# A change to a kernel

A Trainium2 kernel in Tile. Each change is traced through the code before it is run; then its result is given, and at the end why.

## The inputs

From the reference program:

~~~python
D_MODEL = 1024
BATCH = 1
SEQ = 1024
DEPTH = 2
BRANCH_W = D_MODEL // 2
N_BRANCHES = 3
POOL_WINDOWS = (2, 4, 8, 16)
POOL_GROUPS = 4
POOL_GROUP_W = BRANCH_W // POOL_GROUPS
RET_HEADS = 4
RET_HEAD_DIM = BRANCH_W // RET_HEADS
RET_CHUNK = 128
ROPE_BASE = 10000.0
RWKV_HEAD_DIM = 64
RWKV_HEADS = BRANCH_W // RWKV_HEAD_DIM
RWKV_W_LORA = 64
RWKV_A_LORA = 64
RWKV_SHIFT_W = 3 * BRANCH_W + RWKV_W_LORA + RWKV_A_LORA
IN_SPLIT_SIZES = (BRANCH_W, BRANCH_W, BRANCH_W, BRANCH_W, BRANCH_W, BRANCH_W,
                  RWKV_SHIFT_W, BRANCH_W, N_BRANCHES * D_MODEL)
D_IN = sum(IN_SPLIT_SIZES)
NORM_EPS = 1e-6
RET_NORM_EPS = 1e-5
RWKV_NORM_EPS = 64e-5
kernel_name = "hybrid_pool_retention_rwkv7_gated_parallel"
_drawn_inputs = setup_inputs
def setup_inputs(seed: int = 0) -> dict:
    key = jax.random.key(seed)
    ks = jax.random.split(key, 24)
    L, D, W = DEPTH, D_MODEL, BRANCH_W
    nrm = jax.random.normal
    f32 = jnp.float32
    return {
        "x": nrm(ks[0], (BATCH, SEQ, D), f32),
        "c": nrm(ks[1], (BATCH, D), f32),
        "positions": jnp.broadcast_to(jnp.arange(SEQ, dtype=jnp.int32), (BATCH, SEQ)),
        "norm_g": 1.0 + 0.05 * nrm(ks[2], (L, D), f32),
        "w_ada": 0.5 * D ** -0.5 * nrm(ks[3], (L, D, 3 * D), f32),
        "b_ada": 0.01 * nrm(ks[4], (L, 3 * D), f32),
        "w_in": D ** -0.5 * nrm(ks[5], (L, D, D_IN), f32),
        "pool_w": POOL_GROUP_W ** -0.5 * nrm(ks[6], (L, POOL_GROUPS, POOL_GROUP_W, POOL_GROUP_W), f32),
        "pool_scale": 1.0 + 0.1 * nrm(ks[7], (L, W), f32),
        "ret_norm_g": 1.0 + 0.05 * nrm(ks[8], (L, W), f32),
        "rwkv_shift_mu": jax.random.uniform(ks[9], (L, RWKV_SHIFT_W), f32),
        "rwkv_w0": jax.random.uniform(ks[10], (L, W), f32, -6.0, 1.0),
        "rwkv_w2": 0.5 * RWKV_W_LORA ** -0.5 * nrm(ks[11], (L, RWKV_W_LORA, W), f32),
        "rwkv_a0": 0.1 * nrm(ks[12], (L, W), f32),
        "rwkv_a2": 0.5 * RWKV_A_LORA ** -0.5 * nrm(ks[13], (L, RWKV_A_LORA, W), f32),
        "rwkv_k_k": 0.85 + 0.05 * nrm(ks[14], (L, W), f32),
        "rwkv_k_a": 1.0 + 0.05 * nrm(ks[15], (L, W), f32),
        "rwkv_r_k": 0.1 * nrm(ks[16], (L, RWKV_HEADS, RWKV_HEAD_DIM), f32),
        "rwkv_ln_w": 1.0 + 0.05 * nrm(ks[17], (L, W), f32),
        "rwkv_ln_b": 0.01 * nrm(ks[18], (L, W), f32),
        "w_branch": W ** -0.5 * nrm(ks[19], (L, N_BRANCHES, W, D), f32),
        "w_out": D ** -0.5 * nrm(ks[20], (L, D, D), f32),
        "final_g": 1.0 + 0.05 * nrm(ks[21], (D,), f32),
    }
def setup_inputs(seed=0):
    import zlib
    import numpy as np
    out = dict(_drawn_inputs(seed))
    spreads = {}
    factors = {'b_ada': 4.673,
     'pool_scale': 3.8,
     'ret_norm_g': 7.291,
     'rwkv_w2': 7.6,
     'rwkv_a0': 8.0,
     'rwkv_k_k': 4.199,
     'rwkv_k_a': 4.306,
     'rwkv_ln_w': 6.786,
     'rwkv_ln_b': 46.861}
    for name, (base, spread) in spreads.items():
        noise = np.random.default_rng([zlib.crc32(name.encode()), seed]).standard_normal(out[name].shape)
        drawn = base * np.exp(spread * noise) if base else spread * noise
        out[name] = __import__('jax').numpy.asarray(drawn.astype(out[name].dtype))
    for name, factor in factors.items():
        out[name] = (out[name] * factor).astype(out[name].dtype)
    return out
~~~

## The kernel

This version passes the check below. Parts that the changes do not touch are left out, as marked.

~~~python
import math
from collections import deque
from contextlib import ExitStack
import concourse.bass as bass
import concourse.tile as tile
from concourse import mybir
from concourse._compat import with_exitstack
F32 = mybir.dt.float32
F32R = mybir.dt.float32r
I32 = mybir.dt.int32
AF = mybir.ActivationFunctionType
ALU = mybir.AluOpType
PSUM = bass.MemoryType.PSUM
DRAM = bass.MemoryType.DRAM
P = 128
D = 1024
T = 1024
L = 2
W = 512
HF = 512
NKT = D // P
# ... lines 22 to 47 left out
def RW(h):
    return [("k", h), ("r", h), ("v", h)]
def RT(h):
    return [("rq", h), ("rk", h), ("rv", h), ("rg", h)]
def PL(g):
    return [("pu", g), ("pg", g)]
def GT(n, *ds):
    return [("gate", n, d) for d in ds]
def BR(n, *ds):
    return [("br", n, d) for d in ds]
ITEMS = [("lora",)]
for _i in range(4):
    ITEMS += RW(_i) + PL(_i) + RT(_i) + [("wg", _i)]
for _i in range(3):
    ITEMS += GT(_i, *range(8)) + BR(_i, 0, 2, 4, 6)
ITEMS += [("out", d) for d in range(8)]
ADA = []
_n = 0
SHIFT, SCALE = {}, {}
for _c, _k in ((0, 1), (1, 1), (2, 1), (3, 1), (4, 2), (6, 2)):
    _o = sum(len(a[1]) for a in ADA)
    for _i in range(_k):
        SCALE[_c + _i], SHIFT[_c + _i] = _o + _i, _o + _k + _i
    ADA.append((_c, [8 + _c + _i for _i in range(_k)] + [_c + _i for _i in range(_k)], _n))
    _n += 4 * _k
for _c in (16, 20):
# ... lines 74 to 79 stand in the diff
    cp = ctx.enter_context(tc.tile_pool(name="cp", bufs=1))
    hp_ = ctx.enter_context(tc.tile_pool(name="hb", bufs=32))
    wp = ctx.enter_context(tc.tile_pool(name="wp", bufs=2))
    gp = ctx.enter_context(tc.tile_pool(name="gp", bufs=1))
    rp = ctx.enter_context(tc.tile_pool(name="rp", bufs=4))
    tp = ctx.enter_context(tc.tile_pool(name="tp", bufs=4))
    sp = ctx.enter_context(tc.tile_pool(name="sp", bufs=2))
    ps_a = ctx.enter_context(tc.tile_pool(name="psa", bufs=3, space=PSUM))
    ps_m = ctx.enter_context(tc.tile_pool(name="psm", bufs=2, space=PSUM))
    ps_c = ctx.enter_context(tc.tile_pool(name="psc", bufs=1, space=PSUM))
    dp = ctx.enter_context(tc.tile_pool(name="dp", bufs=1, space=DRAM))
    uid = [0]
    def gtile(s):
        return gp.tile([P, 32 * P + 8], F32, tag="G", name=nm(s))
    pin = tc.keep_in_program_order
    def nm(s):
        uid[0] += 1
        return f"{s}_{uid[0]}"
    def slot(tag, n, w=HF):
        def f(s, dt=F32):
            return tp.tile([P, w], dt, tag=tag, name=nm(s), bufs=n)
        return f
    t_rk = slot("rk", 4)
    t_lt = slot("lt", 4)
    t_ri = slot("ri", 14)
    t_mi = slot("mi", 8, HF + 16)
    t_mo = slot("mo", 4, HF + 16)
    t_vp = slot("vp", 2)
    t_cs = slot("cs", 3)
    mi = lambda s: t_mi(s)[:, 0:HF]
    mo = lambda s: t_mo(s)[:, 0:HF]
    def mx(s):
        t = ps_m.tile([P, HF], F32, tag="mx", name=nm(s))
        if len(mxq) == 2:
            behind[t.name] = mxq.popleft()
        mxq.append(t.name)
# ... lines 116 to 121 left out
    def hb(s):
        return hp_.tile([P, HF], F32R, tag="hb", name=nm(s))
    def r8(s):
        return rp.tile([P, 2048], F32, tag="r8", name=nm(s))
# ... lines 126 to 135 left out
    for l in range(L):
        v = cp.tile([P, NVEC], F32, name=f"vec{l}")
        vec.append(v)
# ... lines 139 to 145 left out
    mod = [cp.tile([P, 24], F32, name=f"mod{l}") for l in range(L)]
    acoef = [cp.tile([P, 8], F32, name=f"acoef{l}") for l in range(L)]
    omu = [cp.tile([P, 13], F32, name=f"omu{l}") for l in range(L)]
    oka = [cp.tile([P, 4], F32, name=f"oka{l}") for l in range(L)]
# ... lines 150 to 168 left out
    def cond_act():
        cth = sp.tile([P, 8], F32, tag="mn", name=nm("cth"))
# ... lines 171 to 174 left out
    def ada_load(l, g, slot_, ws, n):
        for _ in range(n):
            w = slot_("wada")
            nc.sync.dma_start(out=w, in_=w_ada[l, ADA[g][2] + len(ws)])
            ws.append(w)
    def ada(l, g, slot_, gap=2200, acc_=t_lt, ws=None):
# ... lines 181 to 183 left out
        late = ws is None
        ws = [] if late else ws
        part = acc if late else mx("ada_ps")[:, 0:W_]
        for kt in range(NKT):
            i, o = divmod(kt * W_, HF)
            if late and o == 0:
                ada_load(l, g, slot_, ws, min(i + 2, 2 * n) - len(ws))
            w = ws[i][:, o : o + W_]
            if kt == 0:
                nc.vector.tensor_scalar_mul(part, w, cact[:, 0:1])
            else:
                nc.vector.scalar_tensor_tensor(
                    part if kt < NKT - 1 else acc, w, cact[:, kt : kt + 1], part, op0=ALU.mult, op1=ALU.add
                )
            yield gap
        if late:
            yield wait(acc)
        ps = mx("adaps")
        for m in range(n):
            mmul(ps[:, m : m + 1], acc[:, m * P : (m + 1) * P], ones)
        ada_end(l, g, ps)
        yield
    def ada_end(l, g, ps):
        c, cols, _ = ADA[g]
# ... lines 208 to 219 left out
    def run(gen):
        for _ in gen:
            pass
    rope_d = dp.tile([3, P, HF], F32, name="rope_d")
    def rope_tables():
        yield 15000
        MAGIC = 12582912.0
        TWO_PI = 2.0 * math.pi
        cw, left = [], TWO_PI
        for _ in range(3):
            e = 2.0 ** (math.frexp(left)[1] - 8)
            cw.append(math.floor(left / e) * e)
            left -= cw[-1]
        cw.append(left)
# ... lines 234 to 252 stand in the diff
            for a in (n, ang):
                nc.vector.tensor_scalar(a, a, PI_F, -PI_F, op0=ALU.min, op1=ALU.max)
            nc.scalar.activation(n[0:64, :], n[0:64, :], AF.Sin)
            nc.scalar.activation(n[64:128, :], ang[64:128, :], AF.Sin)
            for r in range(2):
                nc.sync.dma_start(out=rope_d[h, 64 * r : 64 * r + 64, :], in_=n[0:64, :])
            nc.sync.dma_start(out=rope_d[2, 64 * h : 64 * h + 64, :], in_=n[64:128, :])
# ... lines 260 to 265 stand in the diff
    due = {k: 0.0 for k in names}
    clock = [0.0]
    ET = mybir.EngineType
    idle_at = {ET.DVE: 0.0, ET.Activation: 0.0, ET.Pool: 0.0}
    ready = {}
    mxq = deque()
    behind = {}
    seen = [None]
    def cost(i, e, ins, outs):
        n = max(x.free_size() for x in ins + outs)
        if e == ET.Activation:
            return 215 + 0.75 * n + 90 * (len(ins) - 1)
        if e == ET.Pool:
            return 1100 if n <= 16 and len(ins) > 1 else 260 + 2.1 * n
# ... lines 280 to 286 left out
    def settle():
        if seen[0] is None:
            return
        insts = nc.cur_bb.bb.instructions
        for j in range(seen[0], len(insts)):
            i = insts[j]
            e = i.engine
            if e not in idle_at and e != ET.PE and e != ET.SP:
                continue
            ins, outs = (
                [b for b in (getattr(x, "bass_ap", None) for x in y) if b is not None] for y in (i.ins, i.outs)
            )
            if not outs:
                continue
            t = max([ready.get(x.tensor.name, 0.0) for x in ins] + [0.0])
            base = t if any(x.space == PSUM for x in ins) else clock[0]
            if e == ET.PE:
                t = clock[0] + 280
            elif e != ET.SP:
                c = cost(i, e, ins, outs)
                idle_at[e] = max(idle_at[e], base) + c
                t = max(t + c, idle_at[e]) + 80
                for x in ins:
                    if x.space == PSUM:
                        ready[x.tensor.name] = max(ready.get(x.tensor.name, 0.0), t)
            for x in outs:
                ready[x.tensor.name] = t
        seen[0] = len(insts)
    def await_(out, *ins):
        names = [x.tensor.name for x in ins] + [behind.pop(out.tensor.name, "")]
        clock[0] = max(clock[0], *(ready.get(n, 0.0) for n in names))
    def advance(k):
        q = lanes[k]
        if not q:
            return False
        settle()
        try:
            dt = next(q[0])
        except StopIteration:
            q.popleft()
            dt = 0.0
        due[k] = max(due[k], clock[0]) + (dt or 0.0)
        return True
    def wait(*aps, spare=0.0):
        settle()
        names = [x.tensor.name if hasattr(x, "tensor") else x.name for x in aps]
        t = max(ready.get(n, 0.0) for n in names) + spare
        if len(mxq) == 2:
            t = max(t, ready.get(mxq[0], 0.0) + 600)
        return max(0.0, t - clock[0])
    def pace(limit=900.0):
        settle()
        return max(0.0, idle_at[ET.DVE] - clock[0] - limit)
    def at(*aps):
        return clock[0] + wait(*aps)
    def until(t):
        return max(0.0, t - clock[0])
    def side(*gens):
        q = [[clock[0], g] for g in gens]
        while q:
            e = min(q, key=lambda e: e[0])
            if e[0] > clock[0]:
                yield e[0] - clock[0]
                continue
            settle()
            try:
                dt = next(e[1])
            except StopIteration:
                q.remove(e)
                continue
            e[0] = max(e[0], clock[0]) + (dt or 0.0)
    def pump():
        for k in names:
            while lanes[k] and due[k] <= clock[0] and advance(k):
                pass
    def drain(*ks):
        while any(lanes[k] for k in ks):
            for k in ks:
                if lanes[k]:
                    clock[0] = max(clock[0], due[k])
                    advance(k)
    def finish(k, task):
        while task in lanes[k]:
            clock[0] = max(clock[0], due[k])
            advance(k)
    def add(k, task):
        if not lanes[k]:
            due[k] = clock[0]
        lanes[k].append(task)
        return task
    def mmul(out, lhsT, rhs, start=True, stop=True, timed=False, **kw):
        n = rhs.free_size()
        fast = rhs.dtype == F32R
        settle()
        await_(out, *(() if timed else (lhsT, rhs)))
        m = lhsT.free_size()
        clock[0] += (n + 32) / 2.4 if fast else 2 * max(n, 1.6 * m - 92, m - 16) * 0.875
        return nc.tensor.matmul(out, lhsT=lhsT, rhs=rhs, start=start, stop=stop, **kw)
    def trans(out, in_, timed=False):
        settle()
        await_(out, *(() if timed else (in_,)))
        clock[0] += 109.0
        nc.tensor.transpose(out, in_, ident)
    prog = {}
    early = [set() for _ in range(L)]
    halves = [0] * L
    posts = {}
    gleft = [24] * L
    def kept(l):
        return l + 1 == L
    def out_order(l, part):
        return (2, 3, 0, 4, 5, 1, 6, 7) if kept(l) and part else range(8)
    keep_w = {}
    def plan():
        for l in range(L):
            yield from ((l, it) for it in plan_layer(l))
# ... lines 403 to 410 stand in the diff
                done += 1
                if done < 4:
                    yield from RW(done)
# ... lines 414 to 439 stand in the diff
    assert [next(planner)[1] for _ in range(3)] == FIRST
# ... lines 441 to 449 stand in the diff
        if it[0] == "out" and it[1] >= 2 and kept(l):
            if it[2]:
                wready.append((it, keep_w[it[1]]))
                return
            if it[1] < 6:
                t = r8("wout")
            else:
                if it[1] == 6:
                    keep_w["G"] = gtile("wG")
                t = keep_w["G"][:, 2048 * (it[1] - 6) : 2048 * (it[1] - 5)]
        elif big:
            t = r8("wbig")
        parts = []
        for j in range(2):
            if t is not None:
                o = j * D
                hi, lo = t[:, o : o + HF].bitcast(F32R), t[:, o + HF : o + D].bitcast(F32R)
            else:
                hi = wp.tile([P, HF], F32R, tag="wh", name=nm("wh"), bufs=3)
                lo = wp.tile([P, HF], F32R, tag="wl", name=nm("wl"), bufs=3)
            raw = wp.tile([P, HF], F32, tag="wr", name=nm("wr"), bufs=3)
            nc.sync.dma_start(out=raw, in_=w_all[l, ITEMS.index(it[:2] if it[0] == "out" else it), j])
            split(raw, hi, lo)
            parts.append((hi, lo))
        if it[0] == "out":
            keep_w[it[1]] = parts
        wready.append((it, parts))
    def mm1(ps, w, k, r, start, stop):
        (whi, wlo), (rh, rl) = w, r
        for j, (a, b) in enumerate(((whi, rh), (whi, rl), (wlo, rh))):
            mmul(ps, a[:, k * P : (k + 1) * P], b, start=(start and j == 0), stop=(stop and j == 2))
            pump()
# ... lines 482 to 484 left out
    def acc_ps():
        return ps_a.tile([P, HF], F32, tag="acc", name=nm("acc"))
    def split(src, hi, lo, eng=nc.gpsimd):
        nc.scalar.copy(hi, src)
        eng.tensor_tensor(lo, src, hi.bitcast(F32), op=ALU.subtract)
    def sq_acc(acc, x, first, eng=nc.vector):
        if first:
# ... lines 492 to 499 left out
    def rstd_task(accs, res, late=True):
        n = accs[0].free_size() // P
        ps = mx("ssps")
        for i, acc in enumerate(accs):
            for j in range(n):
                mmul(
# ... lines 506 to 508 left out
        rn = sp.tile([P, 4], F32, tag="rn", name=nm("rn"))[:, 0:n]
        if late:
            nc.scalar.activation(rn, ps[:, 0:n], AF.Sqrt, bias=eps_n, scale=1.0 / D)
            nc.vector.reciprocal(rn, rn)
        else:
            nc.vector.tensor_scalar(rn, ps[:, 0:n], 1.0 / D, NORM_EPS, op0=ALU.mult, op1=ALU.add)
            nc.gpsimd.tensor_tensor(rn, rn, mhalf.to_broadcast([P, n]), op=ALU.pow)
        yield 1200
        if seen[0] is not None:
            yield wait(rn)
        bc = mx("rbc")[:, 0 : n * P]
        for j in range(n):
            mmul(bc[:, j * P : (j + 1) * P], rn[:, j : j + 1].to_broadcast([P, P]), ident)
        res.append(bc)
    def norm_task(l, xs, acc, res, wait, late):
        yield wait
        box = []
        yield from rstd_task(acc, box, False)
        for kt in range(NKT):
# ... lines 528 to 533 stand in the diff
        box = []
        yield from rstd_task(acc, box)
        if h:
            rb = t_lt("rbs")[:, sl]
            nc.scalar.copy(rb, box[0])
        n = sl.stop - sl.start
        m = HF // n
        for d in range(8):
            if d % m == 0:
                o = mo("fin")
            y = o[:, d % m * n : d % m * n + n]
            if h and d in (5, 7):
                nc.gpsimd.tensor_tensor(y, xs[d][:, sl], rb, op=ALU.mult)
            else:
                nc.vector.tensor_tensor(y, xs[d][:, sl], box[0], op=ALU.mult)
# ... lines 549 to 554 left out
    def affine_hi(l, kt, x, res, eng=None):
        nc.scalar.activation(
            x, x, AF.Identity, bias=mod[l][:, SHIFT[kt] : SHIFT[kt] + 1], scale=acoef[l][:, kt : kt + 1]
        )
        hi, lo = hb("hhi"), hb("hlo")
        if eng is nc.vector:
            nc.vector.tensor_copy(hi, x)
        else:
            nc.scalar.copy(hi, x)
        res.append((hi, lo))
    def affine_lo(x, r, eng):
        eng.tensor_tensor(r[1], x, r[0].bitcast(F32), op=ALU.subtract)
    def pool_task(l, g, u, sg):
        pw = [sp.tile([P, P], F32R, tag=f"pw{j}", name=nm("pw"), bufs=1) for j in range(2)]
        raw = mo("pwraw")[:, 0:P]
        nc.sync.dma_start(out=raw, in_=pool_w[l, g])
        split(raw, *pw)
        w = WINDOWS[g]
        XW = HF + 16
        for h in range(2):
            ux = u[h]
            cur, step = ux, 1
            while step < w:
                nxt = t_mo("pt")
                lo = 2 * step - 1
                nc.gpsimd.tensor_tensor(
                    nxt[:, lo:XW], cur[:, lo:XW], cur[:, lo - step : XW - step], op=ALU.add
                )
                cur = nxt
# ... lines 584 to 586 left out
            pin(nc.vector.scalar_tensor_tensor(
                d, cur[:, 16:XW], 1.0 / w, ux[:, 16:XW], op0=ALU.mult, op1=ALU.subtract
            ))
            if h == 0:
                o = CST["cnt"] + 16 * g
                nc.vector.tensor_tensor(d[:, 0:w], cur[:, 16 : 16 + w], cst[:, o : o + w], op=ALU.mult)
                nc.vector.tensor_tensor(d[:, 0:w], d[:, 0:w], ux[:, 16 : 16 + w], op=ALU.subtract)
            yield 2400
            dh, dl = t_mo("pdh", F32R)[:, 0:HF], t_mo("pdl", F32R)[:, 0:HF]
            split(d, dh, dl, nc.vector)
            yield 600
            yield wait(dh, dl, spare=2500)
            ps = mx("pps")
            for j, (a, b) in enumerate(((pw[0], dh), (pw[0], dl), (pw[1], dh))):
                mmul(ps, a, b, start=(j == 0), stop=(j == 2))
# ... lines 602 to 608 left out
    def layer_norm(y, n, w, eps, tile_, eng=nc.vector):
        y3 = y.rearrange("p (n w) -> p n w", w=w)
        mean = sp.tile([P, n], F32, tag="mn", name=nm("mn"))
        nc.vector.tensor_reduce(mean, y3, axis=mybir.AxisListType.X, op=ALU.add)
        nc.vector.tensor_scalar_mul(mean, mean, 1.0 / w)
        yc = tile_("yc")
        yc3 = yc.rearrange("p (n w) -> p n w", w=w)
        eng.tensor_tensor(
            yc3, y3, mean.unsqueeze(2).to_broadcast([P, n, w]), op=ALU.subtract
        )
        sq = tile_("ysq")
# ... lines 620 to 627 left out
    def ret_task(l, hd, qT, kT, vT, sg):
# ... lines 629 to 634 left out
        for h in range(2):
            cl = lambda t, c: t[:, c * P : (c + 1) * P]
            yield wait(kT[h], qT[h])
# ... lines 638 to 643 left out
            yield wait(kT[h])
# ... lines 645 to 647 left out
            kt = mo("rkt")
            nc.scalar.activation(kt, ps, AF.Copy, scale=tl)
            yield 900
            yield wait(vT[h])
# ... lines 652 to 657 left out
            yield wait(kt, vt, spare=1000)
# ... lines 659 to 671 left out
            yield wait(sm, vt, *(x for x in R if x is not None), spare=1500)
# ... lines 673 to 682 left out
            yield wait(yn, spare=3000)
# ... lines 684 to 696 left out
    def rwkv_task(l, hp, kT, rT, vp, lt, lw):
# ... lines 698 to 705 left out
        Z = r8("Z").rearrange("p (c n) -> p c n", n=P)
# ... lines 707 to 712 left out
        def prepare(h):
            cr = slice(8 * h, 8 * h + 8)
            yield wait(*lt[h])
            pss = [mx("lw"), cyt()]
            lora_mm(pss, lw, hc, lt[h])
            sg = t_ri("sg")
            nc.scalar.activation(sg, pss[0], AF.Tanh, bias=vv(l, "w0", hp), scale=0.5)
            yield 400
            aT = t_ri("aT")
            nc.scalar.activation(aT, pss[1], AF.Tanh, bias=vv(l, "a0", hp), scale=0.5)
            sq = t_ri("ksq")
            nc.scalar.activation(sq, kT[h], AF.Square, scale=vv(l, "k_k", hp))
            sqh = t_ri("ksh", F32R)
            nc.scalar.copy(sqh, sq)
            sql = t_ri("ksl", F32R)
            nc.vector.tensor_tensor(sql, sq, sqh.bitcast(F32), op=ALU.subtract)
            Lc = t_ri("Lc")
            for c in range(8):
                if c % 2 == 0:
                    yield pace()
                cc = slice(c * CH, (c + 1) * CH)
                nc.vector.tensor_tensor_scan(Lc[:, cc], one64, sg[:, cc], 0.0, op0=ALU.add, op1=ALU.add)
            yield wait(sqh, sql, spare=1000)
            nps = mx("nps")
            mmul(nps, bone, sqh, start=True, stop=False)
            mmul(nps, bone, sql, start=False, stop=True)
# ... lines 739 to 743 left out
            yield wait(Lc)
# ... lines 745 to 771 left out
            whole[h] = max(at(AR), at(BK))
# ... lines 773 to 775 left out
            rkh = t_ri("rkh", F32R)
            nc.scalar.copy(rkh, rk)
            rkl = t_ri("rkl", F32R)
            nc.gpsimd.tensor_tensor(rkl, rk, rkh.bitcast(F32), op=ALU.subtract)
            yield wait(vp[h])
            ps = mx("vt")
            for c in range(4):
                trans(ps[:, c * P : (c + 1) * P], vp[h][:, c * P : (c + 1) * P])
            for par in range(2):
                nc.scalar.copy(
                    Z[64:128, 8 * h + par : 8 * h + 8 : 2, :],
                    ps[64 * par : 64 * par + 64, :].rearrange("p (c n) -> p c n", n=P),
                )
            rks.append((rkh, rkl))
        def bonus(h):
            yield wait(*rks[h], spare=500)
            ps = mx("bon")
            mmul(ps, bone, rks[h][0], start=True, stop=False)
            mmul(ps, bone, rks[h][1], start=False, stop=True)
            bv = t_ri("bv")
            nc.vector.scalar_tensor_tensor(bv, ps, 0.5, vp[h], op0=ALU.mult, op1=ALU.mult)
# ... lines 797 to 803 stand in the diff
                for c in range(4):
                    trans(ps[:, c * P : (c + 1) * P], jt(BK, slice(0, P), c0 + c), timed=True)
                nc.scalar.copy(BKt[:, c0 : c0 + 4, :], ps.rearrange("p (c n) -> p c n", n=P))
                yield 1300
            for q in range(2):
                c0 = 8 * h + 4 * q
                gps = [mx("g"), cyt()]
                for j in range(4):
                    for hd in range(2):
                        rows = slice(64 * hd, 64 * hd + 64)
                        mmul(gps[hd][:, j * P : (j + 1) * P], jt(BK, rows, c0 + j), jt(AR, rows, c0 + j), timed=True)
                for hd in range(2):
                    u0 = 16 * hd + c0
                    nc.vector.tensor_tensor(
                        G[:, u0 : u0 + 4, :], gps[hd].rearrange("p (u n) -> p u n", n=P), rm, op=ALU.mult
                    )
                yield 2600
            yield from bonus(h)
        yield from prepare(0)
        yield from side(scores(0), prepare(1))
        yield from scores(1)
        prog[(l, hp)] = 0
        MT = r8("MT")
# ... lines 827 to 830 left out
        def back(b):
            q = slice(32 * b, 32 * b + 32)
# ... lines 833 to 835 left out
        def invert():
            for b in range(2):
                q = slice(32 * b, 32 * b + 32)
# ... lines 839 to 843 left out
                nc.scalar.copy(M[q, :], Lo[q, :])
            yield wait(two)
            M3, L3 = (x.rearrange("p (t s) -> p t s", s=32) for x in (M, Lo))
            tm = t_ri("tm")[0:64, :]
# ... lines 848 to 863 left out
        def states():
            for q in range(4):
                yield wait(G, Z)
                ps = mx("av")
                for j in range(8):
                    c, hd = 4 * q + j // 2, j % 2
                    mmul(
                        ps[0:64, j * 64 : j * 64 + 64],
                        G[64:128, 16 * hd + c, 64:128],
                        Z[64:128, c, 64 * hd : 64 * hd + 64],
                    )
                nc.scalar.copy(AV[:, q * HF : (q + 1) * HF], ps[0:64, :])
                yield 1500
        yield from side(states(), invert())
        yield pace()
        back(1)
        whole[1] = at(G)
        yield until(start[0] + 400)
        left = []
        for q in range(2):
            ps = mx("m1")
            for u in range(16):
                uu = 16 * q + u
                mmul(ps[32:64, u * 32 : u * 32 + 32], G[0:32, uu, 96:128], T13[:, uu, :], timed=True)
            nc.scalar.copy(T1[32:64, q * HF : (q + 1) * HF], ps[32:64, :])
            left.append(max(whole[1], at(MT)) + 300)
# ... lines 890 to 903 left out
        yield wait(G)
        SS = [sp.tile([P, P], F32, tag="S", name=nm("S"), bufs=2) for _ in range(2)]
        for S in SS:
            nc.gpsimd.memset(S, 0.0)
        yield wait(MT, *SS)
        yout = []
        for c in range(16):
# ... lines 911 to 930 left out
            yield wait(xst)
# ... lines 932 to 937 left out
            yield wait(Z)
# ... lines 939 to 946 left out
            for hd in range(2):
                cols = slice(64 * hd, 64 * hd + 64)
                mmul(
# ... lines 950 to 953 left out
                    skip_group_check=True,
# ... lines 955 to 957 left out
            yield wait(Sn)
# ... lines 959 to 962 left out
    def rwkv_post(l, hp, h, yn, bv):
        yield 6500
        yield wait(yn, spare=3000)
        ps = mx("yt")
# ... lines 967 to 988 left out
    def rotary(ps, h, dst):
# ... lines 990 to 994 left out
        lo, hi = ps[0:64, :], ps[64:128, :]
        t = mo("rot")
        nc.vector.tensor_tensor(dst, ps, rope[h], op=ALU.mult)
# ... lines 998 to 1007 left out
        raw = wp.tile([P, W], F32, tag="wr", name=nm("lraw"), bufs=3)
# ... lines 1009 to 1013 left out
        nc.scalar.activation(s, ps, AF.Tanh, scale=0.5)
        nc.vector.scalar_tensor_tensor(s, s, 1.0, ps, op0=ALU.add, op1=ALU.mult)
    def evac(item, ps, h):
# ... lines 1017 to 1025 left out
        elif kind in ("k", "r", "v"):
# ... lines 1027 to 1061 left out
        elif kind in ("pg", "rg"):
# ... lines 1063 to 1071 left out
        elif kind in ("rq", "rk"):
# ... lines 1073 to 1088 left out
    xin = [[], []]
# ... lines 1090 to 1093 left out
        for kt in kts:
# ... lines 1095 to 1099 left out
        for kt in kts:
# ... lines 1101 to 1127 left out
        for kt in kts:
# ... lines 1129 to 1133 left out
    def affine(h, kt):
        x = xin[h][kt]
        b, a = mod[0][:, SHIFT[kt] : SHIFT[kt] + 1], acoef[0][:, kt : kt + 1]
        hi, lo = hb("hhi"), hb("hlo")
        nc.scalar.activation(hi, x, AF.Identity, bias=b, scale=a)
        nc.scalar.activation(x, x, AF.Identity, bias=b, scale=a)
        h_cur[h].append((hi, lo))
    def low(eng, h, kt):
        hi, lo = h_cur[h][kt]
        eng.tensor_tensor(lo, xin[h][kt], hi.bitcast(F32), op=ALU.subtract)
    wraw = {}
    def wdma(j, *tiles):
        for i in tiles:
            if j == 0:
                wbig.append(r8("wbig"))
            wraw[j, i] = wp.tile([P, HF], F32, tag="wr", name=nm("wr"), bufs=3)
            nc.sync.dma_start(out=wraw[j, i], in_=w_all[0, i, j])
    def wsp(j, *tiles):
        for i in tiles:
            o = j * D
            hi, lo = wbig[i][:, o : o + HF].bitcast(F32R), wbig[i][:, o + HF : o + D].bitcast(F32R)
# ... lines 1155 to 1164 left out
        for _ in range(n):
            next(g)
    with tc.manual_schedule(engines={ET.PE, ET.DVE, ET.Activation, ET.Pool}):
# ... lines 1168 to 1172 left out
        def both(kt, eng=None):
# ... lines 1174 to 1176 left out
        def astep(g, nxt=None):
# ... lines 1178 to 1190 left out
        for g, n in ((2, 4), (3, 2)):
            for _ in range(n):
                w = wp.tile([P, HF], F32, tag=("wh", "wl")[_ % 2], name=nm("wada"), bufs=3)
                ada_load(0, g, lambda _: w, aw[g], 1)
# ... lines 1195 to 1226 left out
        acc6[0] = [acc_ps() for _ in range(3)]
        mms(0, 0)
        normed(1, 2, 3)
        acc6[1] = [ps_c.tile([P, HF], F32, tag="ch", name=nm("acc")), cyt(), cyt()]
# ... lines 1231 to 1263 left out
        astep(5)
        mms(0, 4)
        mms(1, 4)
        normed(1, 6, 7, eng=V)
        mms(0, 5)
        mms(1, 5, 0, 1)
        steps(gs[5], 1)
        mms(1, 5, 2)
        both(6, V)
        both(7, V)
        wprep(True)
        wprep()
        mms(0, 6)
        mms(0, 7)
# ... lines 1278 to 1283 stand in the diff
        evac(FIRST[i], acc6[0][i], 0)
    for i in range(3):
        evac(FIRST[i], acc6[1][i], 1)
    wprep()
    setup_rest()
    add("mix", rope_tables())
    late_ada = [(0, g) for g in (6, 7)] + [(1, g) for g in range(8)]
    for l in range(L):
        if l:
            enter_layer(l)
        hs = h_cur
        def in_tile(ws, h):
            ps = acc_ps()
            for j in range(2):
                mm3(ps, ws[j], hs[h][4 * j : 4 * j + 4], j == 0, j == 1)
            return ps
        def in_tile2(ws):
            pss = [acc_ps(), acc_ps()]
            for j in range(2):
                for h in range(2):
                    mm3(pss[h], ws[j], hs[h][4 * j : 4 * j + 4], j == 0, j == 1)
            return pss
        if l:
            first = [wready.popleft() for _ in range(3)]
            assert [it for it, _ in first] == FIRST
            for h in range(2):
                finish("norm", ntask[h])
                for it, ws in first:
                    if h == 1 and it == first[0][0]:
                        wprep()
# ... lines 1314 to 1330 stand in the diff
            if (n, h) in ((0, 0), (1, 1)):
                return [t_ri("oz") for _ in range(8)]
            if (n, h) in ((0, 1), (2, 0)):
                return [mi("oy") for _ in range(8)]
            G = gtile("oG")
            return [G[:, i * HF : (i + 1) * HF] for i in range(8)]
        def load_o(n, h):
            at_ = slots_o(n, h)
            for kt in range(4):
                o = mo("ol")
                nc.sync.dma_start(out=o, in_=od[l][n, kt, h])
                hi, lo = (x.bitcast(F32R) for x in at_[2 * kt : 2 * kt + 2])
                split(o, hi, lo)
                osplit[n][h].append((hi, lo))
                yield 1250
        gs_free = [t_ri] * 6 + [t_rk] * 4 + [t_vp] * 2 + [t_cs] * 2
        gs_used = {}
        def gate_tile(key):
            gs_used[key] = gs_free.pop(0)
            gates[key] = gs_used[key]("gs")
            return gates[key]
        brs = deque((n, d) for n in range(3) for d in (0, 2, 4, 6))
        def prefetch():
# ... lines 1354 to 1360 stand in the diff
                            nc.sync.dma_start(out=gate_tile((n, d, h)), in_=gd[n, d, h])
        osplit = [[[], []] for _ in range(3)]
        unsplit = deque()
        otask = {}
        def next_o(n, h):
            if n < 3:
                otask[n, h] = add("norm", load_o(n, h))
        for nh in ((0, 0), (0, 1), (1, 0)):
            next_o(*nh)
        mt = [r8("mrg") for _ in range(4)]
        merged = [[None, None] for _ in range(8)]
        while wready[0][0][0] != "out":
            it, ws = wready.popleft()
            prefetch()
            wprep()
            if it[0] == "wg":
                for h, ps in enumerate(in_tile2(ws)):
                    evac(it, ps, h)
            elif it[0] == "gate":
                n, d = it[1], it[2]
                gleft[l] -= 1
                for h, ps in enumerate(in_tile2(ws)):
                    nc.scalar.activation(gate_tile((n, d, h)), ps, AF.Tanh, scale=0.5)
            else:
                n, d0 = it[1], it[2]
                assert brs.popleft() == (n, d0)
                if (n, d0) == (1, 4):
                    next_o(2, 0)
                for d, h in [(d, h) for h in range(2) for d in (d0, d0 + 1)]:
                    finish("norm", otask[n, h])
                    if d0 == 6 and (d, h) == (d0, 1):
                        next_o(n + 1, 1)
                    ps = acc_ps()
                    mm3(ps, ws[d - d0], osplit[n][h], True, True)
                    o = (d % 2) * T + h * HF
                    m = mt[d // 2][:, o : o + HF]
                    s = gates.pop((n, d, h))
# ... lines 1398 to 1402 left out
                    gs_free.append(gs_used.pop((n, d, h)))
                    merged[d][h] = m
                    if n == 2:
                        unsplit.append((d, h))
                    while unsplit and gleft[l] == 0:
                        d_, h_ = unsplit.popleft()
                        a, b = hb("mhi"), hb("mlo")
                        split(merged[d_][h_], a, b, nc.vector)
                        merged[d_][h_] = (a, b)
        if l:
            drain("ada")
        for task in gate_ada:
            finish("ada", task)
        h_next = [[], []]
        ntask = [None, None]
        if l + 1 < L:
            parts = [(0, slice(0, HF)), (1, slice(0, HF))]
        else:
            parts = [(0, slice(0, HF)), (1, slice(0, HF // 2)), (1, slice(HF // 2, HF))]
        for part, (h, sl) in enumerate(parts):
            if sl.start == 0:
                xs = [None] * 8
                acc = t_rk("ssum")
            for i, d in enumerate(out_order(l, part)):
                it, ws = wready.popleft()
                assert it == ("out", d, part)
                last = (i, h) == (7, 1)
                while last and len(wready) < 3 and l + 1 < L:
                    wprep(big=True)
                if not last:
                    wprep()
                    if kept(l) and part:
                        while len(wready) < 2 and wready[-1][0][:2] != ("out", 7):
                            wprep()
                if sl.start == 0:
                    xr = (mi if h == 0 else t_ri if d < 7 else t_rk)("xres")
                    src = xT if l == 0 else xd[0]
                    nc.sync.dma_start(out=xr, in_=src[d, h])
                    xs[d] = xr
                xr = xs[d][:, sl]
                ps = acc_ps()[:, 0 : xr.free_size()]
# ... lines 1444 to 1461 left out
            if l + 1 < L:
                drain("ada")
# ... lines 1464 to 1466 left out
        drain("norm") if l + 1 == L else None
        h_cur = h_next
def _pack(inputs):
# ... lines 1470 to 1507 left out
    ws = []
    wa = wa.reshape(L, 8, P, 24, P)
    for _, cols, _ in ADA:
# ... lines 1511 to 1521 left out
    ws = []
    for it in ITEMS:
# ... lines 1524 to 1538 left out
    w_all = np.stack(ws, axis=1).reshape(L, len(ITEMS), P, 2, HF)
# ... lines 1540 to 1560 left out
~~~

## The check

Each version is built for the chip and then run in the instruction-level simulator with its race detector on. The run must end, and the outputs must be finite and agree with the reference within bounds. A version can fail by a data race, a semaphore race, a deadlock, NaN or inf, wrong values, a read of memory that it has not written, or a refusal by the build. The simulator fills memory that was never written with NaN and refuses most reads of bytes that still belong to an earlier tile. Tile gives a tile its slot at its first write; tiles of one tag take their slots in the order in which the code first writes them, while other ready work may be reordered; a deadlock over slots is found when the kernel is built.

## Change 1, to the kernel above

~~~diff
--- before.py
+++ after.py
@@ -74,6 +74,7 @@
     ADA.append((_c, [_c + _i for _i in range(4)], _n))
     _n += 8
 FIRST = [("lora",), ("k", 0), ("r", 0)]
+EARLY = (4, 6, 8, 10, 12)
 @with_exitstack
 def trunk_kernel(ctx, tc, xT, cvec, pos, vecs, consts, w_ada, w_all, pool_w, lora_w, out):
     nc = tc.nc
@@ -234,19 +235,19 @@
         PI_F = 3.1415925
         for h in range(2):
             s = slice(h * HF, (h + 1) * HF)
-            pi = t_ri("posi", I32)
+            pi = t_mi("posi", I32)[:, 0:HF]
             tc.keep_in_program_order(nc.sync.dma_start(out=pi, in_=pos[:, s].to_broadcast([P, HF])))
-            ang = t_ri("ang")
+            ang = mi("ang")
             nc.vector.tensor_copy(ang, pi)
             nc.vector.tensor_scalar_mul(ang, ang, cs("freq"))
-            n = t_ri("nrot")
+            n = mi("nrot")
             for big in (4096.0, 1.0):
                 nc.vector.tensor_scalar(n, ang, 1.0 / (TWO_PI * big), MAGIC, op0=ALU.mult, op1=ALU.add)
                 nc.vector.tensor_scalar_sub(n, n, MAGIC)
                 for cc in cw:
                     nc.vector.scalar_tensor_tensor(ang, n, -cc * big, ang, op0=ALU.mult, op1=ALU.add)
                 yield 6000
-            m = t_ri("over")
+            m = mi("over")
             nc.vector.tensor_scalar_add(n, ang, math.pi / 2)
             nc.vector.tensor_scalar(m, n, math.pi, -TWO_PI, op0=ALU.is_gt, op1=ALU.mult)
             nc.vector.tensor_tensor(n, n, m, op=ALU.add)
@@ -260,6 +261,7 @@
             yield 6000
     xd = [dp.tile([8, 2, P, HF], F32, name=f"xd{l}") for l in range(1)]
     gd = dp.tile([3, 8, 2, P, HF], F32, name="gd")
+    hd = [dp.tile([8, 2, P, HF], F32, name=f"hd{l}") for l in range(L)]
     od = [dp.tile([3, 4, 2, P, HF], F32, name=f"od{l}") for l in range(L)]
     names = ("norm", "post", "rwkv", "mix", "ada")
     lanes = {k: deque() for k in names}
@@ -403,8 +405,7 @@
     def plan_layer(l):
         yield from [("lora",)] + RW(0)
         pools = deque(PL(i) for i in range(4))
-        pre = deque(GT(0, *range(8)) + GT(1, 0, 1, 4, 5, 6, 7) + GT(2, 2, 3, 4, 5, 6, 7, 0, 1) + GT(1, 2, 3))
-        late = deque([("wg", 0), ("wg", 1), ("wg", 2)])
+        gates = deque(GT(0, *range(8)) + GT(1, *range(8)) + GT(2, *range(8)))
         done = 0
         while done < 4 or prog.get((l, 3), 0) < 13 or pools or halves[l] < 15:
             if done < 4 and prog.get((l, done), -1) >= 0:
@@ -414,26 +415,17 @@
                 yield from RT(done - 1)
             elif pools and 4 - len(pools) <= done and len(lanes["mix"]) < 2:
                 yield from pools.popleft()
-            elif pre or late:
-                q = late if late and (done == 4 and prog.get((l, 3), -1) >= 0 or not pre) else pre
-                it = q.popleft()
-                early[l].add(it)
-                yield it
-            elif pools:
-                yield from pools.popleft()
-            elif done < 4:
-                done += 1
-                if done < 4:
-                    yield from RW(done)
-                yield from RT(done - 1)
+            elif 24 - len(gates) < EARLY[done]:
+                yield gates.popleft()
             else:
-                break
+                yield ("idle",)
         yield ("merge",)
-        seq = GT(1, 2, 3) + BR(0, 0, 2, 4, 6) + [("wg", 0), ("wg", 1)]
-        seq += GT(1, 0, 1) + BR(1, 0) + [("wg", 2), ("wg", 3)] + BR(1, 2) + GT(1, 4, 5) + BR(1, 4)
-        seq += GT(1, 6, 7) + BR(1, 6)
-        seq += GT(2, 0, 1) + BR(2, 0) + GT(2, 2, 3) + BR(2, 2) + GT(2, 4, 5, 6, 7) + BR(2, 4, 6)
-        yield from [it for it in seq if it not in early[l]]
+        for _ in range(2 + len(gates) % 2):
+            yield gates.popleft()
+        rest = list(gates) + [("wg", i) for i in range(4)]
+        yield ("forms", [(rest[i], rest[i + 1]) for i in range(0, len(rest), 2)])
+        for n in range(3):
+            yield from BR(n, 0, 2, 4, 6)
         for part in range(2 + (l + 1 == L)):
             yield from [("out", d, part) for d in out_order(l, part)]
     planner = plan()
@@ -441,9 +433,11 @@
     wready = deque()
     def wprep(big=False):
         for l, it in planner:
-            if it != ("merge",):
+            if it[0] not in ("merge", "idle", "forms"):
                 break
             wready.append((it, None))
+            if it[0] != "merge":
+                return
         else:
             return
         t = None
@@ -528,6 +522,7 @@
             nc.vector.tensor_tensor(xs[kt], xs[kt], box[0], op=ALU.mult)
             affine_hi(l, kt, xs[kt], res, nc.vector if kt % 2 == 0 else nc.scalar)
             affine_lo(xs[kt], res[kt], nc.gpsimd if late and kt % 2 == 0 else nc.vector)
+            nc.sync.dma_start(out=hd[l][kt, late], in_=xs[kt])
         yield 0
     def final_task(xs, acc, h, sl):
         yield 2500
@@ -797,7 +792,7 @@
             bvs.append(bv)
         whole = [0.0, 0.0]
         def scores(h):
-            yield until(whole[h] + 1000)
+            yield max(until(whole[h] + 1000), wait(Z))
             for q in range(2):
                 ps = mx("bt")
                 c0 = 8 * h + 4 * q
@@ -1278,6 +1273,9 @@
         mms(1, 6)
         mms(1, 7)
     seen[0] = len(nc.cur_bb.bb.instructions)
+    for h in range(2):
+        for kt in range(8):
+            nc.sync.dma_start(out=hd[0][kt, h], in_=xin[h][kt])
     L_ = (0, {}, {}, [])
     L_[3].extend(lora_load(0))
     for i in range(3):
@@ -1314,17 +1312,158 @@
                     evac(it, in_tile(ws, h), h)
         while wready[0][0] != ("merge",):
             it, ws = wready.popleft()
+            if ws is None:
+                clock[0] = max(clock[0], min((due[k] for k in names if lanes[k]), default=0.0))
+                pump()
+                wprep()
+                continue
             wprep()
             for h, ps in enumerate(in_tile2(ws)):
                 evac(it, ps, h)
         wready.popleft()
+        print("merge", uid[0])
         drain("rwkv", "mix")
+        print("drained", uid[0])
         gate_ada = []
         add("ada", iter([6000]))
         while late_ada:
             task = add("ada", ada(*late_ada.pop(0), t_lt))
             if len(gate_ada) < 2:
                 gate_ada.append(task)
+        TT = [[] for _ in range(4)]
+        raws = []
+        def load_h(kt, tile_):
+            for k, h in ((kt, 0), (kt, 1), (kt + 4, 0), (kt + 4, 1)):
+                x = (next(tile_) if kt == 2 else tile_)("traw")
+                nc.sync.dma_start(out=x, in_=hd[l][k, h])
+                raws.append(x)
+        def form(f, room):
+            sub = lambda o, x, y: nc.vector.tensor_tensor(o, x, y, op=ALU.subtract)
+            for kt in range(4):
+                b11, b12, b21, b22 = raws[4 * kt : 4 * kt + 4]
+                if f == 0:
+                    sub(b11, b12, b11)
+                elif f == 1:
+                    sub(b12, b22, b12)
+                    sub(b22, b22, b11)
+                elif f == 3:
+                    sub(b21, b21, b22)
+                x = (b11, b22, b12, b21)[f]
+                hi, lo = room(kt)
+                split(x, hi, lo, nc.vector if kt % 2 else nc.gpsimd)
+                TT[f].append((hi, lo))
+                yield 1300
+        for kt in range(4):
+            load_h(kt, mi if kt < 2 else t_ri if kt == 3 else iter((t_vp, t_vp, t_cs, t_cs)))
+        def roomy(n):
+            t = []
+            def room(kt):
+                if n == 2:
+                    if kt == 0:
+                        t.append(gtile("T"))
+                    o = 2 * kt * HF
+                elif n < 2:
+                    if kt % 2 == 0:
+                        t.append(r8("T"))
+                    o = kt % 2 * D
+                else:
+                    return hb("thi"), hb("tlo")
+                return t[-1][:, o : o + HF].bitcast(F32R), t[-1][:, o + HF : o + D].bitcast(F32R)
+            return room
+        tasks = [add("norm", form(f, roomy(f))) for f in range(3)]
+        print("fill", uid[0], [w[0] for w in wready])
+        while wready[0][0][0] != "forms":
+            print("filler", uid[0], wready[0][0])
+            it, ws = wready.popleft()
+            wprep()
+            for h, ps in enumerate(in_tile2(ws)):
+                evac(it, ps, h)
+        pairs = wready.popleft()[0][1]
+        print("pairs", uid[0], pairs)
+        tasks.append(add("norm", form(3, roomy(3))))
+        drain("post")
+        def loads(i):
+            a, b = pairs[i]
+            r = []
+            for it, j in ((a, 0), (b, 0), (b, 1), (a, 1)):
+                r.append((mi if i % 2 else t_rk)("wraw"))
+                nc.sync.dma_start(out=r[-1], in_=w_all[l, ITEMS.index(it), j])
+            return r
+        def wsplit(x):
+            hi = wp.tile([P, HF], F32R, tag="wh", name=nm("wh"), bufs=3)
+            lo = wp.tile([P, HF], F32R, tag="wl", name=nm("wl"), bufs=3)
+            split(x, hi, lo)
+            return hi, lo
+        def wforms():
+            def comb(x, y, op):
+                t = t_ri("wsum")
+                nc.vector.tensor_tensor(t, x, y, op=op)
+                return t
+            nxt = loads(0)
+            for i in range(len(pairs)):
+                a11, a21, a22, a12 = nxt
+                yield wsplit(a11)
+                s1 = comb(a21, a22, ALU.add)
+                yield wsplit(s1)
+                s2 = comb(s1, a11, ALU.subtract)
+                yield wsplit(s2)
+                yield wsplit(a12)
+                yield wsplit(comb(a11, a21, ALU.subtract))
+                yield wsplit(comb(a12, s2, ALU.subtract))
+                if i + 1 < len(pairs):
+                    nxt = loads(i + 1)
+                yield wsplit(a22)
+        ready_w = deque()
+        source = wforms()
+        def prod(ps, b, first):
+            while len(ready_w) < 3:
+                w = next(source, None)
+                if w is None:
+                    break
+                ready_w.append(w)
+            if len(ready_w) == 1:
+                wprep()
+            w = ready_w.popleft()
+            settle()
+            if not first:
+                clock[0] = max(clock[0], ready.get(ps.tensor.name, 0.0))
+            for k in range(4):
+                ks = slice(k * P, (k + 1) * P)
+                for j, (x, y) in enumerate(((w[0], b[k][0]), (w[0], b[k][1]), (w[1], b[k][0]))):
+                    mmul(ps, x[:, ks], y, start=first and k + j == 0, stop=k == 3 and j == 2, skip_group_check=True)
+                    pump()
+        b11, b21, b22 = hs[0][0:4], hs[0][4:8], hs[1][4:8]
+        t_cc = t_ri
+        for p, (ia, ib) in enumerate(pairs):
+            last = p + 1 == len(pairs)
+            ca = acc_ps()
+            prod(ca, b11, True)
+            cd, cb = acc_ps(), acc_ps()
+            nc.scalar.copy(cb, ca)
+            for f in range(1 if p == 0 else 0):
+                finish("norm", tasks[0])
+            prod(cd, TT[0], True)
+            s5 = t_cc("s5")
+            nc.scalar.copy(s5, cd)
+            if p == 0:
+                finish("norm", tasks[1])
+            prod(cb, TT[1], False)
+            s2 = t_cc("s2")
+            nc.scalar.copy(s2, cb)
+            prod(ca, b21, False)
+            evac(ia, ca, 0)
+            if p == 0:
+                finish("norm", tasks[2])
+            prod(cb, TT[2], False)
+            nc.vector.tensor_tensor(s5, cb, s5, op=ALU.add)
+            evac(ib, s5, 1)
+            prod(cd, b22, False)
+            nc.vector.tensor_tensor(s2, cd, s2, op=ALU.add)
+            evac(ia, s2, 1)
+            if p == 0:
+                finish("norm", tasks[3])
+            prod(cb, TT[3], False)
+            evac(ib, cb, 0)
         merged = None
         gates = {}
         def slots_o(n, h):
@@ -1354,7 +1493,7 @@
             for j in range(min(2, len(brs))):
                 n, d0 = brs[j]
                 for d in (d0, d0 + 1):
-                    if ("gate", n, d) in early[l] and (n, d, 0) not in gates:
+                    if (n, d, 0) not in gates:
                         if j and len(gs_free) < 7:
                             return
                         for h in range(2):
~~~

### Trace

1. The hunks, in order.
- `EARLY` caps the early gates per stage.
- `rope_tables`: four temporaries per half move from tag `ri` (14) to `mi` (8).
- `hd`: new DRAM tiles, `[8,2,P,HF]` per layer.
- `plan_layer`: "idle" and "forms" items; gates and `wg` become pairs.
- `wprep`: "idle" and "forms" append one entry with no weights and return.
- `norm_task` and the prologue write `hd`.
- `scores` waits for `Z`.
- The large block adds `raws` (tags mi, vp, cs, ri), `TT` (r8, G, hb), `wforms` (rk, mi, ri, wh, wl) and `prod` (`acc`, 3 banks).
- `prefetch` drops its test on `early`.

2. Rope. A half needs `posi`, `ang`, `nrot` and `over`, 4 of the 8 `mi` slots; each slot is HF+16 wide and sliced to HF. The I32 view is 4 bytes per element, as before. No space grows. Other holders of `mi` at that time are partly in left-out lines, so nothing follows from this.

3. `hd` names. `ret_task(l, hd, ...)` and `for hd in range(2)` are local to other functions, so `norm_task` reaches the DRAM list. Layer 0 writes all 16 blocks from `xin[h][kt]`; layer 1 writes `hd[l][kt, late]`. The value passed as `late` is in a left-out line. Given 0 and 1, every block that `load_h` reads has a writer.

4. Is the algebra right? `form` gives f=0: T1 = B12−B11. f=1: T3 = B22−B12 and T2 = B22−T1. f=3: B21−T2. The weights come in the order A11, S1 = A21+A22, S2 = S1−A11, A12, A11−A21, A12−S2, A22, and `prod` consumes them in that order.
ca = P1 + A12·B21 = C11. cb = P1 + S2·T2 = U2, then U3. `s5` = U3 + P5 = C22. cd = P5 + S4·B22, so `s2` = U2 + that = C12. Finally cb = U3 + A22(B21−T2) = C21. Each `evac` receives the right item and half. The algebra closes.

5. Does `prod(cb, TT[1], False)` accumulate onto data that ScalarE wrote? The Trainium skill's PSUM page says ScalarE writes leave the written-bits alone, and a matmul without `first_mm` adds only where the bit is set. The bank of `cb` was used before by full-width `acc` matmuls (512 columns, start=True), which set every column. The half-width `out` products come only at the end of layer 1. The bits are set, so it adds.

6. `hb` slots. `h_cur` holds 16 pairs, all 32 slots. `form(3)` asks for 8. The quadrant `hs[1][0:4]` is not among `b11, b21, b22`, so its 8 tiles are free after the last filler. `mi`: `raws` takes 8; `loads(1)` comes at the fifth `prod`, and `form(3)` releases those tiles independently of it. This closes.

7. Tag `wh` has `bufs=3`. An ordinary item makes two `wh` tiles (`for j in range(2)`). `prod` holds at most three forms, and its `if len(ready_w) == 1: wprep()` assumes `wready` holds no weights when the forms begin. Is it empty then?
Before layer 0's loop, the printed code calls `wprep(True)`, `wprep()` and, after the evacuations of `FIRST`, `wprep()` again. `FIRST` takes its weights through `wdma`/`wsp` and is skipped in the planner by the `assert`. No printed line pops `wready` before the loop, and `if l:` skips layer 0. So `wready` starts with three entries: v0 (in r8), then pu0 and pg0.

8. The count through the loop. Each trip pops one and preps one; the idle branch does the same. The count stays 3, apart from "merge", which `wprep` appends in addition to the next item.
A late sequence with two fillers: [idle, idle, idle] → [idle, idle, merge, f1] → [idle, merge, f1, f2] → [merge, f1, f2, forms]. Merge is popped with no prep.
Filler trip 1: pop f1, `wprep` → [f2, forms, br(0,0)]. Trip 2: pop f2, `wprep` → [forms, br(0,0), br(0,2)].
A third filler only shifts this by one trip: since "forms" counts as one entry, two `br` items always stand behind it. Non-idle items before the merge give the same count.

9. What do those two items hold? A `br` item is neither "out" nor big, so `t` is None, and it takes `wh` and `wl` tiles twice. In code order the `wh` tag is written: f1 (2), f2 (2), br(0,0) j0, j1, br(0,2) j0, j1, then `wsplit(a11)`. Once the fillers finish, br(0,0) j0, j1 and br(0,2) j0 fill all three slots. br(0,2) j1 waits for one of them, and `wsplit(a11)` stands behind it in the same tag.

10. Could a `br` tile be released first? Its readers are `mm3(ps, ws[d - d0], osplit[n][h], True, True)` in the loop after all pairs, each into a fresh `acc_ps()`. Tag `acc` is first written in code order, so that `ps` comes after the first pair's `ca`. `ca` is first written by `prod(ca, b11, True)`, which reads the split of a11.
The cycle: a11's split needs a `wh` slot; the slots need the br(0,0) products; those need their `acc` turn; that turn needs `ca`; `ca` needs a11's split. Reordering other ready work cannot break it, because both tags keep their first-write order.

11. Was the same lookahead harmless before? Then the items of a layer after `FIRST` were consumed in the order of their preparation, so among them the oldest `wh` holder was the next read. Here fourteen or so items of weights are made after the two `br` items but used before them. In layer 1, `wready` is emptied by the three pops and one `wprep` follows, so its depth is 1: at "forms" nothing is left, and the assumption holds. Layer 0 alone breaks it.

12. The idle loop: could it spin for ever in Python? It moves the clock to the smallest due time and pumps, so lanes advance. The lines that raise `halves` are left out; any non-ending there would also be a hang.

13. Weighing. The algebra, the written-bits and the `hb` release hold. The certain fault is the `wh`/`wl` and `acc` slot cycle in layer 0, independent of the schedule and met while slots are assigned at build, before any value exists. The forecast is a deadlock found by the build.

Verdict before the run: it deadlocks (chance of passing: 5 in 100).

### Result

The version deadlocked.

~~~text
DeadlockException: Deadlock detected!
Tile wraw_1372_7830 (needed by I-7831, InstDMACopy from kernel.py::1390) is waiting for a slot of tag 'rk' of pool 'tp' (bufs=4); all of that tag's slots are held by wraw_1292_7509, wraw_1293_7511, wraw_1294_7513, wraw_1295_7515.
Tile S_2522_13801 (needed by I-13803, InstMemset from kernel.py::902) is waiting for a slot of tag 'S' of pool 'sp' (bufs=2); all of that tag's slots are held by S_2230_12088, S_2231_12089.
Tile wh_1280_7427 (needed by I-7431, InstTensorCopy from kernel.py::482) is waiting for a slot of tag 'wh' of pool 'wp' (bufs=3); all of that tag's slots are held by wh_1255_7298, wh_1258_7304, wh_1277_7421.
Tile wraw_1483_8348 (needed by I-8349, InstDMACopy from kernel.py::1390) is waiting for a slot of tag 'mi' of pool 'tp' (bufs=8); all of that tag's slots are held by wraw_1333_7652, wraw_1334_7654, wraw_1335_7656, wraw_1336_7658, wraw_1409_8003, wraw_1410_8005, wraw_1411_8007, wraw_1412_8009.
Tile wr_1604_8847 (needed by I-8848, InstDMACopy from kernel.py::465) is waiting for a slot of tag 'wr' of pool 'wp' (bufs=3); all of that tag's slots are held by wr_1282_7429, wr_1583_8793, wr_1586_8799.
Tile gs_1713_9288 (needed by I-9289, InstDMACopy from kernel.py::1500) is waiting for a slot of tag 'vp' of pool 'tp' (bufs=2); all of that tag's slots are held by gs_1651_9008, gs_1652_9010.
If the tiles on a line above must be live at the same time, raise bufs= for their tag or give some of them another tag.
  line 1695, in kernel: with tile.TileContext(nc) as tc:
~~~

## Trying a fix

Steps 9 and 10 found it. Likely wh_1255 and wh_1258 are br(0,0), wh_1277 and the waiting wh_1280 br(0,2); wraw_1292 to wraw_1295 are the first pair's unsplit weights. A repair can stop preparation at "forms"; a guard in wprep covers every caller.

~~~diff
--- before.py
+++ after.py
@@ -433,4 +433,6 @@
     wready = deque()
     def wprep(big=False):
+        if wready and wready[-1][0][0] == "forms":
+            return
         for l, it in planner:
             if it[0] not in ("merge", "idle", "forms"):
~~~

The fillers now run down to "forms" alone, so only weight forms ask for wh and wl; the last prod, with one form left, prepares br(0,0), as in layer 1. Layer 0 then keeps one item ahead and ends by making FIRST in three of four r8 slots, free once the merge is split. The risk lies in later slots and in left-out evac and post code, which the deadlock hid. Chance of passing: 66 in 100.

The patched version passed the check.

The run confirms that the cycle is gone and that no second fault lay behind it in the check; the patched version was not run on a chip. The guard cures the fault. It gives up the preparation of two `br` items before the weight forms in layer 0, and with it the deeper lookahead over the `br` and `out` items of that layer. The forecast's doubt about `evac` and the posts rested on left-out lines.

## Why change 1 failed

The rule, given under "The check", is that tiles of one tag take their slots in the order in which the code first writes them. Before the change, the items of a layer after `FIRST` were consumed in the order of their preparation, so among them the oldest holder of `wh` was the next one read. The forms broke that order: their weights are written after those of the prepared `br` items and read before them.

On a chip. The build stops while the instructions are being ordered, so no program exists and nothing reaches a chip.

The trace in hindsight. Steps 7 to 10 decided it: depth three in layer 0, two `br` items behind "forms", three slots of `wh`, and the cycle through `acc`. The result settles that the idle loop of step 12 ended in Python, since the build reached scheduling. Step 3 rested on the left-out value of `late`, and step 5 on the earlier use of the `acc` banks; the pass of the patched version supports both.

To carry over. When a change inserts work that draws on the same tag as a prefetch queue, count the queue's depth at that point, and check that no prefetched tile is read only after the inserted work that needs its slot.
